# A change to a kernel

A Trainium2 kernel in raw Bass. Each change is traced through the code before it is run; then its result is given, and at the end why.

## The inputs

From the reference program:

~~~python
D_MODEL = 2048
BATCH = 1
SEQ = 256
DEPTH = 1
CHUNK = 64
N_MEM = 256
N_BRANCH = 3
D_CONV = D_MODEL // 2
CONV_WIDTH = 31
ATTN_HEAD_DIM = 64
D_ATTN = D_MODEL // 2
N_ATTN_HEADS = D_ATTN // ATTN_HEAD_DIM
LEFT_CHUNKS = 8
BAND = LEFT_CHUNKS + 1
MAX_REL = 256
N_MEM_HEADS = 4
D_MEM = D_MODEL // 2
MEM_HEAD_DIM = D_MEM // N_MEM_HEADS
D_FF = ((8 * D_MODEL // 3 + 255) // 256) * 256
FFN_CONV_WIDTH = 3
D_IN = 2 * D_CONV + 3 * D_ATTN + D_MEM + N_BRANCH * D_MODEL
SPLITS = (2 * D_CONV, 2 * D_CONV + 3 * D_ATTN, 2 * D_CONV + 3 * D_ATTN + D_MEM)
EPS = 1e-6
NEG_INF = -1e30
HEAD_DIM = 64
N_MIXERS = 4
HEADS_PER_MIXER = 8
GROUP_WIDTH = HEADS_PER_MIXER * HEAD_DIM
MIX_WIDTH = N_MIXERS * GROUP_WIDTH
N_HEADS_TOTAL = N_MIXERS * HEADS_PER_MIXER
SCALE = HEAD_DIM ** -0.5
REL_BUCKETS = 32
REL_MAX_DIST = 2048
DILATED_CONFIGS = ((128, 1), (512, 4), (2048, 16))
SWA_WINDOW = 128
SWA_KV_HEADS = 2
MOBA_BLOCK = 256
MOBA_TOPK = 3
NSA_KV_HEADS = 2
NSA_CMP_BLOCK = 32
def setup_inputs(seed=0):
    out = dict(first_inputs(seed))
    for name, value in second_inputs(seed + 1).items():
        if name != "x":
            out[name + "_2"] = value
    return out
def setup_inputs(seed=0):
    import zlib
    import numpy as np
    out = dict(_drawn_inputs(seed))
    spreads = {}
    factors = {'mem_norm_g': 7.987,
     'gate_b': 2.787,
     'conv_b': 2.804,
     'conv_ln_b': 5.496,
     'rel_bias': 4.691,
     'ffn_conv_b': 2.709,
     'norm1_g_2': 8.0,
     'norm2_g_2': 3.362,
     'nsa_pe_k_2': 8.0,
     'nsa_cmp_w1_k_2': 2.932,
     'nsa_cmp_w2_k_2': 2.779,
     'sinks_2': 64.0,
     'mix_norm_g_2': 8.0,
     'final_g_2': 7.968}
    for name, (base, spread) in spreads.items():
        noise = np.random.default_rng([zlib.crc32(name.encode()), seed]).standard_normal(out[name].shape)
        drawn = base * np.exp(spread * noise) if base else spread * noise
        out[name] = __import__('jax').numpy.asarray(drawn.astype(out[name].dtype))
    for name, factor in factors.items():
        out[name] = (out[name] * factor).astype(out[name].dtype)
    return out
~~~

## The kernel

This version passes the check below. Parts that the changes do not touch are left out, as marked.

~~~python
from contextlib import ExitStack, contextmanager
import numpy as np
import concourse.bass as bass
from concourse import mybir
F32 = mybir.dt.float32
F32R = mybir.dt.float32r
U32 = mybir.dt.uint32
ALU = mybir.AluOpType
ACT = mybir.ActivationFunctionType
AX = mybir.AxisListType
P = 128
S = 256
D = 2048
DC = D // P
HALF = D // 2
HC = HALF // P
TAPS = 31
PAD = TAPS - 1
# ... lines 19 to 21 left out
NE = 16
EPS = 1e-6
NEG = -1e30
NCMP = (S - 32) // 16 + 1
RAW = 4
SPL = 4
AHEAD = SPL - 1
POOLC = 75
SCRATCH = 2048
POOL_AT = SCRATCH + 128
# ... lines 32 to 38 left out
    for _, n, who in PHASES:
# ... lines 40 to 45 left out
NT = len(OWN)
BASE = {}
_at = 0
# ... lines 49 to 63 stand in the diff
          ("norm1_g", 16), ("norm2_g", 16), ("mix2_g", 16), ("final2_g", 16), ("gate_b", 48),
          ("conv_b", 8), ("ln_g", 8), ("ln_b", 8), ("ada_b", 96),
          ("fconv_w", 3 * 88), ("fconv_b", 88), ("conv_w", TAPS * 8)]
# ... lines 67 to 72 left out
class Tile:
    def __init__(self, k, i=None, n=0, body=None):
        self.k, self.i, self.n, self.body = k, i, n, k if body is None else body
    def __add__(self, m):
        return Tile(self.k + m, self.i, self.n, self.body)
    def plus(self, value, slope):
        return value if self.i is None else value + slope * self.i
    def count(self):
        return self.plus(self.k + 1, self.n)
    def emptied(self, who):
        if self.i is None:
            return OWN[:max(self.k + 1, 0)].count(who)
        each = OWN[self.body:self.body + self.n].count(who)
        if each == 0:
            return OWN[:self.k + 1 + self.n].count(who)
        return OWN[:self.k + 1 + self.n].count(who) - each + each * self.i
# ... lines 89 to 103 left out
def wait(eng, sem, value):
    if not isinstance(value, int) or value > 0:
        eng.wait_ge(sem, value)
# ... lines 107 to 152 left out
    out, at = [], 0
    for kind, _, c in SECOND:
        out.append(at)
        at = at if (kind == "quad" and c < 3) or (kind == "three" and c < 2) else 1 - at
# ... lines 157 to 180 left out
    return sum(bias_dmas(x) for x in ALL_UNITS[u % 2:u + 1:2])
# ... lines 182 to 192 left out
for _name, _ in NORMS:
# ... lines 194 to 209 left out
def build(nc, tiles, ada_tiles, x_d, mem_d, params_d, crow_d, rel_rev, onehot_d, maskrow_d, ident_d,
          cmpmask_d, tab_d, sinks_d, rbias_d, router_d, gd_d, w2_d, pe_d, grp_d, tri_d, out, fbias_d):
    with ExitStack() as ctx:
        def sb(name, shape, dt=F32):
            return ctx.enter_context(nc.sbuf_tensor(name, shape, dt))
# ... lines 215 to 219 left out
        xw_hi = nc.alloc_sbuf_tensor_at("xw_hi", [P, DC, P], F32R, offset=POOL_AT + 16 * 1024)
        xw_lo = nc.alloc_sbuf_tensor_at("xw_lo", [P, DC, P], F32R, offset=POOL_AT + 24 * 1024)
# ... lines 222 to 227 left out
        h_hi = sb("h_hi", [P, 4, S], F32R)
# ... lines 229 to 231 left out
        ident = sb("ident", [P, P])
        small = sb("small", [P, 912])
        rstd = sb("rstd", [P, S])
        var = sb("var", [P, S])
        mod = sb("mod", [P, 96])
        scale1 = sb("scale1", [P, DC])
        scale2 = sb("scale2", [P, DC])
        ada_acc = sb("ada_acc", [P, ADA_EACH])
# ... lines 240 to 246 stand in the diff
        psP = psY[:, 2, :]
        psO = psY[:, 3, :]
# ... lines 249 to 252 left out
        hi_done, lo_done, used = sem("tile_hi_done"), sem("tile_lo_done"), sem("tile_multiplied")
        emptied = {"A": sem("sums_emptied_act"), "D": sem("sums_emptied_dve")}
        L = {n: sem(f"loaded_{n}") for n in
             ("par", "par_mem", "mem0", "mem1", "mem2", "mem3", "x", "x_again", "ident", "tables", "sinks", "cmp", "gd", "router", "crow")}
        names = ["ones_set", "squares_ready", "sums_part", "variance_ready", "std_ready", "normed_ready",
# ... lines 258 to 261 left out
                 "bias_rows_stored", "gd_hi", "gd_lo", "gd_sums", "gd_sigmoid", "gd_turned", "gd_ready", "cmp_in", "cmp_hi", "cmp_lo",
                 "cmp_gelu", "cmp_tanh", "cmp_gelu_turned", "cmp_gelu_copied", "cmp_out", "cmp_ready", "cv_silu", "router_hi",
# ... lines 264 to 270 stand in the diff
        W = {n: sem(n) for n in names}
        pieces_landed = [[sem(f"first_piece{k}_{p}") for p in range(4)] for k in range(2)]
        bias_landed = [sem(f"bias_landed{i}") for i in range(2)]
        ada_landed = [sem(f"ada_landed{i}") for i in range(3)]
        def pc(name, j=None, n=1):
            at, width = PCOL[name]
            if j is None:
                return par[:, at:at + width]
            return par[:, at + j:at + j + n] if isinstance(j, int) else par[:, bass.ds(j + at, n)]
        def chunks(a, n):
            return pool[:, a:a + n, :]
        def flat(a, n):
            return pool[:, a:a + n, :].rearrange("p c s -> p (c s)")
        X, MEMX, KM, VM = 0, 16, 32, 40
        QM, Q, CV = 48, 56, 64
        K, V = 16, 24
# ... lines 287 to 291 left out
        H = 32
        ADA, CROW = (0, 8, 62), 52
        US, YS, HF = 20, 25, 48
        LANE, GAIN_SQ, FINAL_LANE, GAIN_LANE = 72, 62, 70, 71
        VAR2, RSTD2 = 16, 17
        PRE = 0
        KP, SQM, GSIG, RSIG = 30, 24, 62, 63
# ... lines 299 to 301 left out
        ES, COMBR, YS2, PERM, PT, TRI = 52, 56, 60, 68, 71, 74
        XT = 0
        GDRAW, RRAW = 60, 60
        slots = flat(CV, 11)[:, 0:(HC + 1) * (S + PAD)].rearrange("p (c s) -> p c s", c=HC + 1)
# ... lines 306 to 318 left out
        zero = col(1)
# ... lines 320 to 324 left out
        w8, m8, g8 = col(8), col(16), col(16)
        score, emask, picked = col(2 * NE), col(2 * NE), col(2 * NE)
        pair, gi2, one_hot, gid, best = col(8), col(2), col(8), col(4), col(4)
        cw, cw_big, cw_sum, in_group, rank8, rank, key = col(8), col(8), col(2), col(8), col(8), col(2), col(6)
        cs = col(12)
        rcol = col(2)
        iota = col(NE)
# ... lines 332 to 336 left out
        def _(sp):
# ... lines 338 to 344 left out
            def load_bias(units, u, at, scratch):
# ... lines 346 to 348 left out
                wait(sp, W["max_ready"], at + u - 1)
# ... lines 350 to 366 left out
            for g in range(4):
                sp.dma_start(chunks(MEMX + 4 * g, 4), mem_d[:, 4 * g:4 * g + 4, :]).then_inc(L[f"mem{g}"], 16)
# ... lines 369 to 374 left out
            for n in range(4, 24):
                load_tile(Tile(BASE["glu"] + n))
                if n == 6:
                    sp.wait_ge(W["masks_set"], 1)
# ... lines 379 to 381 left out
            def load_ada(j, slot, i=None):
                if i is None:
                    wait(sp, W["ada_done"], j - 2)
                else:
                    sp.wait_ge(W["ada_done"], i * ADA_EACH + (j - 2))
                sp.dma_start(flat(ADA[slot], 8), ada_tiles[j if i is None else i * ADA_EACH + j])\
                    .then_inc(ada_landed[slot], 16)
            sp.wait_ge(W["act_lo_ready"], split_end("ffn"))
# ... lines 390 to 401 left out
            with sp.Fori(0, G1 - 2) as i:
                ffn_loads(Tile(f0 + 12, i, 12), i, None)
            ffn_loads(Tile(f0 + 12 * (G1 - 1)), None, G1 - 2)
            for n in range(len(SECOND)):
                load_tile(Tile(BASE["two"] + n))
                for u in ticks_at(n - 6, 0, N_UNITS) + ticks_at(n - 6, 1, N_UNITS):
                    if u == 0:
# ... lines 409 to 415 stand in the diff
                    t = Tile(at + k)
# ... lines 417 to 428 stand in the diff
            sp.wait_ge(W["output_stored"], 128)
        @block.scalar
        def _(act):
            def split(t):
                if t.i is None and t.k >= NT:
                    return
                wait(act, used, (t + -SPL).count())
                act.wait_ge(landed[t.k % RAW], t.plus(16 * (t.k // RAW + (t.k % RAW > 1)), 16 * (t.n // RAW)))
                nc.scalar.activation(w_hi[:, t.k % SPL, :], raw[:, t.k % RAW, :], ACT.Copy).then_inc(hi_done, 1)
# ... lines 438 to 447 left out
            def linear(name, n, dest, scale, peeled=0):
                with act.Fori(0, (n - peeled) // 4) as i:
                    for k in range(4):
                        t = Tile(BASE[name] + peeled + k, i, 4)
                        split(t + AHEAD)
                        nc.scalar.activation(pool[:, bass.ds(i * 4 + (dest + peeled + k), 1), :], lower_sums(t), ACT.Copy,
                                             scale=scale).then_inc(W["lower_copied"], 1)
            def token_sums(t, s, dest, scale=None):
                act.wait_ge(used, (t + 3).count())
                for tt in range(2):
                    ins = nc.scalar.activation(pool[:, dest:dest + 4, tt * P:tt * P + P],
                                               psT[:, s, tt * 512:tt * 512 + 512].rearrange("p (c s) -> p c s", c=4),
                                               ACT.Copy if scale is None else ACT.Identity,
                                               scale=1.0 if scale is None else scale[:, tt:tt + 1])
# ... lines 462 to 479 left out
            def square(name, g, src, sq=SQ):
                at = SQ_AT[name] + g
                wait(act, W["sums_part"], at - 1)
                nc.scalar.activation(chunks(sq + 4 * (at % 2), 4), (cv[:, 4 * g:4 * g + 4, :] if name == "lnvar" else chunks(src + 4 * g, 4)),
                                     ACT.Square).then_inc(W["squares_ready"], 1)
            def group_squares(name, g, src, sq):
                if g == 0:
                    wait(act, W["sums_part"], SQ_AT[name])
# ... lines 488 to 800 left out
            for n, (kind, dest, x) in enumerate(SECOND):
# ... lines 802 to 828 left out
                elif kind == "rows":
                    act.wait_ge(used, t.count())
                    sums = psT[:, SLOT2[n], 0:S]
                    if dest - K2 in SECOND_KEYS:
                        nc.scalar.activation(pool[:, dest, :], sums, ACT.Identity, bias=zero, scale=upper_half)
                        nc.scalar.activation(pool[:, SECOND_KEYS[dest - K2], :], sums, ACT.Identity, bias=zero,
                                             scale=lower_half).then_inc(emptied["A"], 1)
                    else:
                        nc.scalar.activation(pool[:, dest, :], sums, ACT.Copy, scale=x).then_inc(emptied["A"], 1)
# ... lines 838 to 844 left out
            act.wait_ge(used, BASE["moe"] - 12)
            nc.scalar.activation(hflat[:, 0:256], flat(RRAW, 1)[:, 0:256], ACT.Copy).then_inc(W["router_hi"], 1)
            for g in range(4):
                if g < 3:
                    act.wait_ge(emptied["D"], OWN[:BASE["moe"] - 3 + g].count("D"))
                    group_squares("norm2", g, H, SQ)
                for c in range(4 * g, 4 * g + 4):
                    if g == 3:
                        if c < 15:
                            act.wait_ge(W["tail_chunk"], 3 + c - 11)
                        else:
                            act.wait_ge(emptied["D"], OWN[:BASE["moe"]].count("D"))
                        last_square("norm2", c - 12, H, SQ)
                    nc.scalar.activation(pool[:, PRE + c, :], pool[:, H + c, :], ACT.Identity, bias=zero,
                                         scale=scale2[:, c:c + 1]).then_inc(W["pre_ready"], 1)
            std("norm2")
            act.wait_ge(used, BASE["moe"])
            nc.scalar.activation(ident_r[:, :], ident[:, :], ACT.Copy).then_inc(W["ident_r_set"], 1)
            hi_shifted("norm2", PRE, mod[:, 48:64])
            act.wait_ge(W["router_sums"], 1)
            nc.scalar.activation(pool[0:NE, RSIG, :], psO[0:NE, 0:S], ACT.Sigmoid).then_inc(W["router_sigmoid"], 1)
# ... lines 866 to 870 left out
            for k in range(AHEAD):
                split(Tile(BASE["moe"] + k))
            act.wait_ge(W["perms_turned"], 1)
            pairs = psS.rearrange("p a b -> p (a b)")
            nc.scalar.activation(flat(PT, 3), pairs[:, 0:3 * S], ACT.Copy)
            nc.scalar.activation(cs, pairs[:, 3 * S:3 * S + 12], ACT.Copy).then_inc(W["perms_copied"], 1)
# ... lines 877 to 942 stand in the diff
            def idle_products(n, into=None):
                for _ in range(n):
                    nc.tensor.matmul(psS[:, 1, 0:P] if into is None else into, ones[:, :], ones[:, :],
                                     start=True, stop=True)
            def begin(t):
                pe.wait_ge(lo_done, t.count())
                for who in "AD":
                    wait(pe, emptied[who], (t + -2).emptied(who))
            def three(ps_out, w, x_hi, x_lo, k, first, last):
                slot = w.k % SPL
                wh, wl = w_hi[:, slot, k * P:k * P + P], w_lo[:, slot, k * P:k * P + P]
# ... lines 954 to 959 left out
            def both(dst, w, a, k, first, last):
                slot = w.k % SPL
                wh, wl = w_hi[:, slot, k * P:k * P + P], w_lo[:, slot, k * P:k * P + P]
# ... lines 963 to 1110 left out
                                last = nc.tensor.matmul(dst[:, 0:NCMP], q, keys_c[unit["half"]], start=True, stop=True)
# ... lines 1112 to 1428 left out
            narrow_turned(NE, RSIG).then_inc(W["router_turned"], 1)
# ... lines 1430 to 1460 left out
            def weights(t, at, n):
                slot = t.k % SPL
                return w_hi[:, slot, at:at + n], w_lo[:, slot, at:at + n]
            def big_part(t, part, j):
                for n in range(4):
                    dst = psT[:, part, S * n:S * n + S]
                    for i in range(4):
                        k = 4 * j + i
                        wh, wl = weights(t, 512 * i + P * n, P)
# ... lines 1470 to 1473 left out
            def window_part(t, part, j, half):
                dst = psT[:, part, 512 * half:512 * half + 512]
                for i in range(4):
                    k = 4 * j + i
                    wh, wl = weights(t, 512 * i, 512)
                    nc.tensor.matmul(dst, xw_hi[:, k, :], wh, start=k == 0, stop=False)
# ... lines 1480 to 1485 stand in the diff
                pe.wait_ge(lo_done, t.count())
                if k == 0:
# ... lines 1488 to 1528 stand in the diff
                    dst = psY[:, 2 * (n % 2) + c // 2, S * (c % 2):S * (c % 2) + S]
                    for k in range(4):
# ... lines 1531 to 1570 stand in the diff
            step = Tally(W["dve_step"])
            def link(ins):
                dve.wait_ge(step.sem, step.add(ins))
            def lo(t):
                if t.i is None and t.k >= NT:
                    return
                dve.wait_ge(hi_done, t.count())
                nc.vector.tensor_tensor(w_lo[:, t.k % SPL, :], raw[:, t.k % RAW, :],
                                        w_hi[:, t.k % SPL, :].bitcast(F32), ALU.subtract).then_inc(lo_done, 1)
# ... lines 1580 to 2123 left out
            dve.wait_ge(W["pre_ready"], 32)
# ... lines 2125 to 2142 left out
            for n, (a, b) in enumerate([(0, 1), (0, 2), (0, 3), (1, 2), (1, 3), (2, 3)]):
                into = by_tile(pair) if n else by_tile(g8)[:, :, 0:4]
                link(nc.vector.tensor_tensor(into, member[:, :, a, :], member[:, :, b, :], ALU.add))
# ... lines 2146 to 2148 left out
            link(nc.vector.tensor_copy(gi2, idx[:, :, 0]))
            nc.vector.tensor_tensor(by_tile(one_hot), per_row(iota[:, 0:4], 4), per_tile(gi2, 4), ALU.is_equal)\
                .then_inc(W["one_hot"], 1)
# ... lines 2152 to 2163 stand in the diff
            nc.vector.reduce_sum(rank, by_tile(rank8), AX.X)
            link(nc.vector.tensor_scalar(emask, emask, -NEG, NEG, ALU.mult, ALU.add))
            nc.vector.scalar_tensor_tensor(key.rearrange("p (s t) -> p s t", t=2), rank.unsqueeze(1).to_broadcast([P, 3, 2]),
# ... lines 2167 to 2171 left out
            link(nc.vector.tensor_tensor(by_tile(picked), per_row(iota, NE), per_tile(by_tile(best)[:, :, 1], NE),
                                         ALU.is_equal))
# ... lines 2174 to 2177 left out
            link(nc.vector.reciprocal(cw_sum, cw_sum))
            link(nc.vector.tensor_tensor(by_tile(cw), by_tile(cw), per_tile(cw_sum, 4), ALU.mult))
# ... lines 2180 to 2190 stand in the diff
                dve.wait_ge(W["expert_silu"], e + 1)
                if s == 0:
                    link(nc.vector.tensor_tensor(flat(HF, 4), psT[:, 1, :], flat(ES, 4), ALU.mult))
# ... lines 2194 to 2251 stand in the diff
                y = chunks(PRE + 2 * p, 2)
                nc.vector.tensor_tensor(y, y, rstd[:, :].unsqueeze(1).to_broadcast([P, 2, S]), ALU.mult)\
                    .then_inc(W["final_ready"], 1)
        @block.gpsimd
        def _(pl):
# ... lines 2257 to 2266 left out
            def link(ins):
                pl.wait_ge(step.sem, step.add(ins))
# ... lines 2269 to 2285 left out
            pl.dma_start(grp, grp_d[:, 0:NE]).then_inc(L["sinks"], 16)
            pl.dma_start(iota, grp_d[:, NE:2 * NE]).then_inc(L["sinks"], 16)
# ... lines 2288 to 2295 left out
            ins.then_inc(W["masks_set"], 1)
            attend(MEM_UNITS, 0, SC1)
            attend(LOCAL_UNITS, 4, SC1)
            for c in range(1, HC):
                pl.wait_ge(W["conv_done"], c + 1)
                wait(pl, W["conv_lane"], c - 1)
# ... lines 2302 to 2312 left out
            pl.dma_start(chunks(H, DC), x_d).then_inc(L["x_again"], 16)
# ... lines 2314 to 2387 left out
        up, dn = up.reshape(n, 8, P, 2048), dn.reshape(n, 4, P, 2048)
# ... lines 2389 to 2398 left out
    up = cut(a["w_up"][0], 16, 1)
    two = a["w_in_2"][0]
    o = np.cumsum([0, 512, 512, 512, 512, 128, 128, 512, 512, 512, 512, 128, 128, 128, 128, 128, 128, 24])
    part = [two[:, o[n]:o[n + 1]] for n in range(17)]
# ... lines 2403 to 2463 left out
~~~

## The check

Each version is built for the chip and then run in the instruction-level simulator with its race detector on. The run must end, and the outputs must be finite and agree with the reference within bounds. A version can fail by a data race, a semaphore race, a deadlock, NaN or inf, wrong values, a read of memory that it has not written, or a refusal by the build. The simulator fills memory that was never written with NaN and refuses most reads of bytes that still belong to an earlier tile.

## Change 1, to the kernel above

~~~diff
--- before.py
+++ after.py
@@ -49,15 +49,34 @@
 for _name, _n, _ in PHASES:
     BASE[_name] = _at
     _at += _n
-EXPERTS = [(0, 0)]
-for _s in range(1, 4):
-    EXPERTS += [(_s, _j) for _j in range(4)] + [(0, _s)]
+EXPERTS = [(0, 0), (1, 0), (1, 1), (1, 2), (1, 3), (0, 1), (3, 0), (3, 1), (0, 2), (3, 2), (3, 3), (0, 3),
+           (2, 0), (2, 1), (2, 2), (2, 3)]
+GATHERED_BY = {0: 1, 1: 3, 3: 2}
+GATHERED_AS = {1: 1, 3: 2, 2: 3}
+SCATTERED_BY = {1: 1, 3: 3}
+HT = 64
 def gate_at(e):
     return BASE["moe"] + (12 * e - 4 if e else 0)
 def up_at(e):
+    if e == NE - 1:
+        return BASE["moe"] + 12 * e
     return BASE["moe"] + (12 * e + 4 if e else 4)
 def down_at(e):
-    return BASE["moe"] + (12 * e + 12 if e < NE - 1 else 12 * NE - 4)
+    return BASE["moe"] + (12 * e + 12 if e < NE - 2 else 12 * e + 16 if e == NE - 2 else 12 * NE - 4)
+def bigs(e):
+    return sum(s == 0 for s, _ in EXPERTS[:e])
+def opens(e):
+    s, j = EXPERTS[e]
+    return j == 0 or (s == 3 and j == 2)
+def closes(e):
+    s, j = EXPERTS[e]
+    return j == 3 or (s == 3 and j == 1)
+def stages():
+    out = [("gate", 0), ("up", 0)]
+    for e in range(1, NE - 1):
+        out += [("gate", e), ("down", e - 1), ("up", e)]
+    return out + [("gate", NE - 1), ("up", NE - 1), ("down", NE - 2), ("down", NE - 1)]
+STAGES = stages()
 def turned(e):
     return sum(s > 0 for s, _ in EXPERTS[:e + 1])
 PARAMS = [("mem_norm_g", 16), ("mix_norm_g", 16), ("ffn_norm_g", 16), ("final_norm_g", 16),
@@ -240,7 +259,6 @@
         gain1 = sb("gain1", [P, DC])
         idx = sb("idx", [P, 2, 8], U32)
         idx_big = sb("idx_big", [P, 8], U32)
-        gid_u = sb("gid_u", [P, 4], U32)
         psT = ps("psT", [P, 2, 1024])
         psY = ps("psY", [P, 4, 512])
         psS = psY[:, 0:2, :]
@@ -264,7 +282,8 @@
                  "router_lo", "router_sums", "router_sigmoid", "router_turned", "one_hot", "group_counts", "group_ids", "ident_r_set",
                  "tokens_turned", "tokens_copied", "perms_ready", "perms_turned", "rows_ready", "perms_copied",
                  "rows_copied", "gathered", "window_hi", "window_lo", "expert_silu", "expert_hidden",
-                 "expert_turned", "expert_down", "group_out", "output_stored", "final_ready", "masks_set", "c_act",
+                 "expert_turned", "expert_down", "group_out", "group_added",
+                 "gate_lower", "gate_whole", "up_lower", "scattered", "output_stored", "final_ready", "masks_set", "c_act",
                  "mean_sums", "lanes_added", "ffn_lower", "ffn_y", "gates_half", "lower_copied", "lower_pairs", "gated_product", "gate_done", "glu_done", "wo_added", "pool_step", "last_squares", "gain_squares", "gain_lanes",
                  "gain_last_squares", "gain_sums", "rstd_ready", "normed_pairs", "tail_chunk",
                  "carried", "pre_ready", "rstd_columns", "rstd_columns_copied", "conv_lane", "centred_lane", "first_hi", "first_lo"]
@@ -409,7 +428,7 @@
                         sp.wait_ge(W["bias_rows_stored"], 16)
                     load_bias(SECOND_UNITS, u, 20, SC2)
             sp.wait_ge(W["group_ids"], 1)
-            group = [sp.value_load(gid_u[0:1, s:s + 1], min_val=0, max_val=3) for s in range(4)]
+            group = [sp.value_load(idx_big[0:1, s:s + 1], min_val=0, max_val=3) for s in range(4)]
             def load_expert(at, e, part):
                 s, j = EXPERTS[e]
                 for k in range(4):
@@ -417,12 +436,13 @@
                     wait(sp, lo_done, (t + -RAW).count())
                     sp.dma_start(raw[:, t.k % RAW, :], tiles[group[s] * 48 + (BASE["moe"] + 12 * j + 4 * part + k)])\
                         .then_inc(landed[t.k % RAW], 16)
-            for e in range(NE):
-                load_expert(gate_at(e), e, 0)
-                if e:
-                    load_expert(down_at(e - 1), e - 1, 2)
-                load_expert(up_at(e), e, 1)
-            load_expert(down_at(NE - 1), NE - 1, 2)
+            for stage, e in STAGES:
+                if stage == "gate":
+                    load_expert(gate_at(e), e, 0)
+                elif stage == "up":
+                    load_expert(up_at(e), e, 1)
+                else:
+                    load_expert(down_at(e), e, 2)
             for p in range(8):
                 sp.wait_ge(W["final_ready"], p + 1)
                 sp.dma_start(out[:, 2 * p:2 * p + 2, :], chunks(PRE + 2 * p, 2)).then_inc(W["output_stored"], 16)
@@ -877,66 +897,99 @@
             act.wait_ge(W["rows_ready"], 1)
             nc.scalar.activation(flat(COMBR, 4), psY[:, 2:4, :].rearrange("p a b -> p (a b)"), ACT.Copy)\
                 .then_inc(W["rows_copied"], 1)
+            def half_of(j):
+                return slice(512 * (j % 2), 512 * (j % 2) + 512)
             def expert_silu(e):
                 s, j = EXPERTS[e]
                 act.wait_ge(used, gate_at(e) + 4)
                 wait(act, W["expert_hidden"], e)
                 if s == 0:
-                    ins = nc.scalar.activation(flat(ES, 4), psT[:, 0, :], ACT.Silu)
+                    nc.scalar.activation(flat(ES, 4), psT[:, 0, :], ACT.Silu).then_inc(W["expert_silu"], 1)
+                elif s < 3:
+                    nc.scalar.activation(flat(ES, 2), psT[:, 0, half_of(j)], ACT.Silu).then_inc(W["expert_silu"], 1)
                 else:
-                    ins = nc.scalar.activation(flat(ES, 2), psT[:, 0, 512 * (j % 2):512 * (j % 2) + 512], ACT.Silu)
-                ins.then_inc(W["expert_silu"], 1)
+                    nc.scalar.activation(flat(ES + 2, 2)[0:HT, :], psT[HT:P, 0, half_of(j)], ACT.Copy)\
+                        .then_inc(W["gate_lower"], 1)
+            def folded_silu(e):
+                act.wait_ge(W["gate_whole"], EXPERTS[e][1] + 1)
+                nc.scalar.activation(flat(ES, 2)[0:HT, :], flat(ES + 2, 2)[0:HT, :], ACT.Silu)\
+                    .then_inc(W["expert_silu"], 1)
+            def up_lower_rows(e):
+                act.wait_ge(used, up_at(e) + 4)
+                nc.scalar.activation(flat(HF + 2, 2)[0:HT, :], psT[HT:P, 1, half_of(EXPERTS[e][1])], ACT.Copy)\
+                    .then_inc(W["up_lower"], 1)
             def expert_hi(e):
                 s, j = EXPERTS[e]
-                if e:
+                if 0 < e < NE - 1:
                     act.wait_ge(used, down_at(e - 1) + 4)
+                at = 512 if e == NE - 1 else 0
                 if s == 0:
                     act.wait_ge(W["expert_hidden"], e + 1)
                     ins = nc.scalar.activation(h_hi[:, :, :], chunks(HF, 4), ACT.Copy)
+                elif s < 3:
+                    act.wait_ge(W["expert_turned"], turned(e))
+                    ins = nc.scalar.activation(hflat[:, at:at + 512], psT[:, 1, half_of(j)], ACT.Copy)
                 else:
                     act.wait_ge(W["expert_turned"], turned(e))
-                    ins = nc.scalar.activation(hflat[:, 0:512], psT[:, 1, 512 * (j % 2):512 * (j % 2) + 512], ACT.Copy)
+                    ins = nc.scalar.activation(hflat[:, 0:512].rearrange("p (c t) -> p c t", c=4)[:, :, 0:HT],
+                                               psT[:, 1, half_of(j)].rearrange("p (c t) -> p c t", c=4)[:, :, 0:HT],
+                                               ACT.Copy)
                 ins.then_inc(W["hidden_hi"], 1)
             def window_hi(s):
+                n = P if s < 3 else HT
                 for b in range(4):
-                    act.wait_ge(W["gathered"], 4 * s - 3 + b)
-                    nc.scalar.activation(xw_hi[:, 4 * b:4 * b + 4, :].rearrange("p c s -> p (c s)"), psY[:, b, :],
+                    act.wait_ge(W["gathered"], 4 * GATHERED_AS[s] - 3 + b)
+                    nc.scalar.activation(xw_hi[:, 4 * b:4 * b + 4, 0:n],
+                                         psY[:, b, :].rearrange("p (c t) -> p c t", c=4)[:, :, 0:n],
                                          ACT.Copy).then_inc(W["window_hi"], 1)
-            for e in range(NE):
+            def group_sums(e, n):
+                act.wait_ge(used, down_at(e) + n + 1)
+                nc.scalar.activation(flat(YS2 + 2 * n, 2), psY[:, n, :], ACT.Copy).then_inc(W["group_out"], 1)
+            for stage, e in STAGES[:-1]:
                 s, j = EXPERTS[e]
-                for k in range(4):
-                    if k == 2 and e:
-                        expert_hi(e - 1)
-                    split(Tile(gate_at(e) + k + AHEAD))
-                expert_silu(e)
-                if e:
-                    last_s, last_j = EXPERTS[e - 1]
+                if stage == "gate":
                     for k in range(4):
-                        split(Tile(down_at(e - 1) + k + AHEAD))
-                        if last_s and last_j == 3:
-                            act.wait_ge(used, down_at(e - 1) + k + 1)
-                            nc.scalar.activation(flat(YS2 + 2 * k, 2), psY[:, k, :], ACT.Copy)\
-                                .then_inc(W["group_out"], 1)
-                for k in range(4):
-                    if k == 2 and s == 0 and j < 3:
-                        window_hi(j + 1)
-                    split(Tile(up_at(e) + k + AHEAD))
-            expert_hi(NE - 1)
+                        if k == 0 and e and EXPERTS[e - 1][0] == 3:
+                            up_lower_rows(e - 1)
+                        if k == 2 and e:
+                            expert_hi(e - 1)
+                        split(Tile(gate_at(e) + k + AHEAD))
+                    expert_silu(e)
+                elif stage == "down":
+                    for k in range(4):
+                        if k == 2 and e == NE - 2:
+                            expert_hi(NE - 1)
+                        split(Tile(down_at(e) + k + AHEAD))
+                        if k == 1 and EXPERTS[e + 1][0] == 3:
+                            folded_silu(e + 1)
+                        if EXPERTS[e] in ((1, 3), (3, 1)):
+                            group_sums(e, k)
+                else:
+                    for k in range(4):
+                        if k == 2 and s == 0 and j in GATHERED_BY:
+                            window_hi(GATHERED_BY[j])
+                        split(Tile(up_at(e) + k + AHEAD))
             split(Tile(NT - 1))
             nc.scalar.activation(warm_root, zero, ACT.Sqrt)
+            def final_gain(c):
+                nc.scalar.activation(pool[:, PRE + c, :], pool[:, H + c, :], ACT.Identity, bias=zero,
+                                     scale=pc("final2_g", c)).then_inc(W["pre_ready"], 1)
+            for n in range(3):
+                group_sums(NE - 1, n)
             for g in range(4):
                 if g < 3:
-                    act.wait_ge(W["expert_down"], 12 + g + 1)
+                    act.wait_ge(W["expert_down"], 16 + g + 1)
                     group_squares("final2", g, H, HF)
+                    if g == 1:
+                        group_sums(NE - 1, 3)
                 for c in range(4 * g, 4 * g + 4):
                     if g == 3:
                         if c < 15:
                             act.wait_ge(W["tail_chunk"], 6 + c - 11)
                         else:
-                            act.wait_ge(W["expert_down"], 16)
+                            act.wait_ge(W["expert_down"], 20)
                         last_square("final2", c - 12, H, HF)
-                    nc.scalar.activation(pool[:, PRE + c, :], pool[:, H + c, :], ACT.Identity, bias=zero,
-                                         scale=pc("final2_g", c)).then_inc(W["pre_ready"], 1)
+                    final_gain(c)
             std("final2")
         @block.tensor
         def _(pe):
@@ -1480,6 +1533,19 @@
                     nc.tensor.matmul(dst, xw_hi[:, k, :], wl, start=False, stop=False)
                     last = nc.tensor.matmul(dst, xw_lo[:, k, :], wh, start=False, stop=k == DC - 1)
                 last.then_inc(used, 1)
+            def stacked(dst, x, wh, wl, first, end):
+                if not end:
+                    nc.tensor.matmul(dst, x, wh, start=first, stop=False)
+                    return nc.tensor.matmul(dst[0:HT], x[:, 0:HT], wl, start=False, stop=False)
+                nc.tensor.matmul(dst[0:HT], x[:, 0:HT], wl, start=False, stop=False)
+                return nc.tensor.matmul(dst, x, wh, start=False, stop=True)
+            def stacked_part(t, part, j, half):
+                dst = psT[:, part, 512 * half:512 * half + 512]
+                for i in range(4):
+                    k = 4 * j + i
+                    wh, wl = weights(t, 512 * i, 512)
+                    last = stacked(dst, xw_hi[:, k, :], wh, wl, k == 0, k == DC - 1)
+                last.then_inc(used, 1)
             def expert_part(e, part, k):
                 s, j = EXPERTS[e]
                 t = Tile((up_at(e) if part else gate_at(e)) + k)
@@ -1488,41 +1554,50 @@
                     wait(pe, W["expert_hidden"] if part else W["expert_silu"], e)
                 if s == 0:
                     big_part(t, part, k)
-                else:
-                    if part == 0:
-                        pe.wait_ge(W["window_lo"], 4 * s - 3 + k if j == 0 else 4 * s)
-                    window_part(t, part, k, j % 2)
+                    return
+                if part == 0:
+                    g = 4 * GATHERED_AS[s]
+                    pe.wait_ge(W["window_lo"], g - 3 + k if j == 0 else g)
+                (window_part if s < 3 else stacked_part)(t, part, k, j % 2)
             def turn(e):
-                half = EXPERTS[e][1] % 2
+                s, j = EXPERTS[e]
+                half, n = j % 2, P if s < 3 else HT
                 pe.wait_ge(W["expert_hidden"], e + 1)
                 for c in range(4):
-                    last = nc.tensor.transpose(psT[:, 1, 512 * half + P * c:512 * half + P * c + P],
-                                               flat(HF, 2)[:, P * c:P * c + P], ident[:, :])
+                    at = 512 * half + P * c
+                    last = nc.tensor.transpose(psT[:, 1, at:at + n], flat(HF, 2)[0:n, P * c:P * c + P], ident[0:n, 0:n])
                 last.then_inc(W["expert_turned"], 1)
             def window_down(e, n):
-                s, j = EXPERTS[e]
+                s = EXPERTS[e][0]
                 t = Tile(down_at(e) + n)
                 pe.wait_ge(lo_done, t.count())
                 if n == 0:
                     pe.wait_ge(W["hidden_lo"], G1 + e + 1)
-                    pe.wait_ge(W["expert_down"], 4 * s)
+                    pe.wait_ge(W["expert_down"], 4 * bigs(e))
                 for c in range(4):
                     wh, wl = weights(t, 512 * c, 512)
-                    xh, xl = hh[:, P * c:P * c + P], hl[:, P * c:P * c + P]
-                    nc.tensor.matmul(psY[:, n, :], xh, wh, start=j == 0 and c == 0, stop=False)
+                    at = P * c + (512 if e == NE - 1 else 0)
+                    xh, xl = hh[:, at:at + P], hl[:, at:at + P]
+                    first, end = opens(e) and c == 0, closes(e) and c == 3
+                    if s == 3:
+                        last = stacked(psY[:, n, :], xh, wh, wl, first, end)
+                        continue
+                    nc.tensor.matmul(psY[:, n, :], xh, wh, start=first, stop=False)
                     nc.tensor.matmul(psY[:, n, :], xh, wl, start=False, stop=False)
-                    last = nc.tensor.matmul(psY[:, n, :], xl, wh, start=False, stop=j == 3 and c == 3)
+                    last = nc.tensor.matmul(psY[:, n, :], xl, wh, start=False, stop=end)
                 last.then_inc(used, 1)
             def big_down(e, n):
                 j = EXPERTS[e][1]
                 t = Tile(down_at(e) + n)
+                s = SCATTERED_BY.get(j)
                 pe.wait_ge(lo_done, t.count())
                 if n == 0:
-                    wait(pe, W["group_out"], 4 * j)
-                    if e == NE - 1:
-                        idle_products(12, psY[:, 3, 0:P])
+                    if j == 3:
+                        pe.wait_ge(W["group_added"], 4)
+                    else:
+                        wait(pe, W["group_out"], 4 * j)
                     pe.wait_ge(W["hidden_lo"], G1 + e + 1)
-                    pe.wait_ge(W["window_lo"], 4 * min(j + 1, 3))
+                    pe.wait_ge(W["window_lo"], (4, 8, 8, 12)[j])
                 else:
                     wait(pe, W["expert_down"], 4 * j + n - 1)
                 for c in range(4):
@@ -1531,40 +1606,60 @@
                         wh, wl = weights(t, 512 * k + P * c, P)
                         nc.tensor.matmul(dst, wh, h_hi[:, k, :], start=k == 0, stop=False)
                         nc.tensor.matmul(dst, wh, h_lo[:, k, :], start=False, stop=False)
-                        last = nc.tensor.matmul(dst, wl, h_hi[:, k, :], start=False, stop=k == 3 and j == 0)
-                    if j:
+                        last = nc.tensor.matmul(dst, wl, h_hi[:, k, :], start=False, stop=k == 3 and s is None)
+                    if s:
                         last = nc.tensor.matmul(dst, flat(YS2, 8)[:, P * (4 * n + c):P * (4 * n + c) + P],
-                                                pool[:, PT + j - 1, :], start=False, stop=True)
+                                                pool[:, PT + s - 1, :], start=False, stop=True)
                 last.then_inc(used, 1)
+            def scatter(n):
+                pe.wait_ge(W["group_out"], 8 + n + 1)
+                if n > 1:
+                    pe.wait_ge(W["expert_down"], 16 + n - 1)
+                for c in range(4):
+                    last = nc.tensor.matmul(psT[:, n % 2, S * c:S * c + S],
+                                            flat(YS2, 8)[:, P * (4 * n + c):P * (4 * n + c) + P],
+                                            pool[:, PT + 1, :], start=True, stop=True)
+                    if c % 2:
+                        last.then_inc(W["scattered"], 1)
             def gather(s):
+                n = P if s < 3 else HT
                 if s == 1:
                     pe.wait_ge(W["perms_copied"], 1)
                     pe.wait_ge(W["rows_copied"], 1)
+                elif s == 3:
+                    pe.wait_ge(W["group_out"], 4)
                 else:
-                    pe.wait_ge(W["group_out"], 4 * s - 4)
+                    pe.wait_ge(W["group_added"], 4)
                 for b in range(4):
                     for c in range(4):
                         for tt in range(2):
-                            last = nc.tensor.matmul(psY[:, b, P * c:P * c + P],
+                            last = nc.tensor.matmul(psY[:, b, P * c:P * c + n],
                                                     flat(XT + 8 * tt, 8)[:, P * (4 * b + c):P * (4 * b + c) + P],
-                                                    pool[:, PERM + s - 1, tt * P:tt * P + P], start=tt == 0, stop=tt == 1)
+                                                    pool[:, PERM + s - 1, tt * P:tt * P + n], start=tt == 0, stop=tt == 1)
                     last.then_inc(W["gathered"], 1)
             pe.wait_ge(W["tokens_copied"], 8)
-            for e in range(NE):
+            for stage, e in STAGES[:-1]:
                 s, j = EXPERTS[e]
-                for k in range(4):
-                    expert_part(e, 0, k)
-                    if k == 1 and e and EXPERTS[e - 1][0]:
-                        turn(e - 1)
-                if e:
+                if stage == "gate":
+                    for k in range(4):
+                        expert_part(e, 0, k)
+                        if k == 1 and e and EXPERTS[e - 1][0]:
+                            turn(e - 1)
+                elif stage == "down":
                     for n in range(4):
-                        (window_down if EXPERTS[e - 1][0] else big_down)(e - 1, n)
-                for k in range(4):
-                    expert_part(e, 1, k)
-                    if k == 1 and s == 0 and j < 3:
-                        gather(j + 1)
+                        (window_down if s else big_down)(e, n)
+                        if n == 1 and e == NE - 2:
+                            turn(NE - 1)
+                else:
+                    for k in range(4):
+                        expert_part(e, 1, k)
+                        if k == 1 and s == 0 and j in GATHERED_BY:
+                            gather(GATHERED_BY[j])
             for n in range(4):
-                big_down(NE - 1, n)
+                window_down(NE - 1, n)
+                if n:
+                    scatter(n - 1)
+            scatter(3)
             run_sums("final2", HF, 56, psF)
         @block.vector
         def _(dve):
@@ -2152,12 +2247,11 @@
             link(nc.vector.tensor_tensor(by_tile(emask), per_row(grp, NE), per_tile(gi2, NE), ALU.is_equal))
             link(nc.vector.tensor_tensor(score, score, emask, ALU.mult))
             dve.wait_ge(W["group_counts"], 1)
-            link(nc.vector.tensor_copy(w8[:, 0:4], psP[:, 0:4]))
+            link(nc.vector.scalar_tensor_tensor(w8[:, 0:4], psP[:, 0:4], 4.0, iota[:, 0:4], ALU.mult, ALU.subtract))
             link(nc.vector.max(m8[:, 0:8], w8))
-            link(nc.vector.max_index(idx_big[:, :], m8[:, 0:8], w8))
-            link(nc.vector.tensor_copy(gid[:, 0:1], idx_big[:, 0:1]))
-            link(nc.vector.scalar_tensor_tensor(gid[:, 1:4], iota[:, 0:3], gid[:, 0:1], iota[:, 0:3], ALU.is_ge, ALU.add))
-            nc.vector.tensor_copy(gid_u[:, :], gid).then_inc(W["group_ids"], 1)
+            nc.vector.max_index(idx_big[:, :], m8[:, 0:8], w8).then_inc(W["group_ids"], 1)
+            dve.wait_ge(W["group_ids"], 1)
+            link(nc.vector.tensor_copy(gid, idx_big[:, 0:4]))
             nc.vector.tensor_tensor(rank8, psP[:, 4:12], one_hot, ALU.mult)
             link(nc.vector.tensor_tensor(in_group.rearrange("p (s t) -> p s t", t=2), gid.unsqueeze(2).to_broadcast([P, 4, 2]),
                                          gi2.unsqueeze(1).to_broadcast([P, 4, 2]), ALU.is_equal))
@@ -2180,11 +2274,22 @@
             nc.vector.tensor_tensor(by_tile(cw_big), by_tile(cw), per_tile(in_group[:, 0:2], 4), ALU.mult)
             for s in range(3):
                 for tt in range(2):
-                    ins = nc.vector.tensor_scalar(pool[:, PERM + s, tt * P:tt * P + P], flat(TRI, 1)[:, 0:P],
-                                                  key[:, 2 * s + tt:2 * s + tt + 1], None, ALU.is_equal)
+                    slots = pool[:, PERM + s, tt * P:tt * P + P]
+                    numbers = flat(TRI, 1)[:, 0:P]
+                    if s == 2:
+                        slots = slots.rearrange("p (h t) -> p h t", h=2)
+                        numbers = flat(TRI, 1)[:, 0:HT].unsqueeze(1).to_broadcast([P, 2, HT])
+                    ins = nc.vector.tensor_scalar(slots, numbers, key[:, 2 * s + tt:2 * s + tt + 1], None, ALU.is_equal)
             ins.then_inc(W["perms_ready"], 1)
             for k in range(AHEAD):
                 lo(Tile(BASE["moe"] + k))
+            def half_of(j):
+                return slice(512 * (j % 2), 512 * (j % 2) + 512)
+            def gate_rows(e):
+                j = EXPERTS[e][1]
+                dve.wait_ge(W["gate_lower"], j + 1)
+                lower = flat(ES + 2, 2)[0:HT, :]
+                nc.vector.tensor_tensor(lower, psT[0:HT, 0, half_of(j)], lower, ALU.add).then_inc(W["gate_whole"], 1)
             def expert_hidden(e):
                 s, j = EXPERTS[e]
                 dve.wait_ge(used, up_at(e) + 4)
@@ -2194,58 +2299,93 @@
                     nc.vector.tensor_tensor(chunks(HF, 4), chunks(HF, 4),
                                             pool[:, COMBR + j, :].unsqueeze(1).to_broadcast([P, 4, S]), ALU.mult)\
                         .then_inc(W["expert_hidden"], 1)
+                elif s < 3:
+                    nc.vector.scalar_tensor_tensor(flat(HF, 2), psT[:, 1, half_of(j)],
+                                                   cs[:, 4 * s - 4 + j:4 * s - 3 + j], flat(ES, 2), ALU.mult, ALU.mult)\
+                        .then_inc(W["expert_hidden"], 1)
                 else:
-                    nc.vector.scalar_tensor_tensor(flat(HF, 2), psT[:, 1, 512 * (j % 2):512 * (j % 2) + 512],
-                                                   cs[:, 4 * s - 4 + j:4 * s - 3 + j], flat(ES, 2), ALU.mult, ALU.mult)\
+                    dve.wait_ge(W["up_lower"], j + 1)
+                    lower = flat(HF + 2, 2)[0:HT, :]
+                    link(nc.vector.tensor_tensor(lower, psT[0:HT, 1, half_of(j)], lower, ALU.add))
+                    nc.vector.scalar_tensor_tensor(flat(HF, 2)[0:HT, :], lower, cs[0:HT, 8 + j:9 + j],
+                                                   flat(ES, 2)[0:HT, :], ALU.mult, ALU.mult)\
                         .then_inc(W["expert_hidden"], 1)
             def expert_lo(e):
                 s, j = EXPERTS[e]
                 dve.wait_ge(W["hidden_hi"], G1 + e + 1)
+                at = 512 if e == NE - 1 else 0
                 if s == 0:
                     ins = nc.vector.tensor_tensor(h_lo[:, :, :], chunks(HF, 4), h_hi[:, :, :].bitcast(F32), ALU.subtract)
+                elif s < 3:
+                    ins = nc.vector.tensor_tensor(hl[:, at:at + 512], psT[:, 1, half_of(j)], hh[:, at:at + 512],
+                                                  ALU.subtract)
                 else:
-                    ins = nc.vector.tensor_tensor(hl[:, 0:512], psT[:, 1, 512 * (j % 2):512 * (j % 2) + 512], hh[:, 0:512],
-                                                  ALU.subtract)
+                    ins = nc.vector.tensor_tensor(
+                        h_hi[:, :, :].rearrange("p c s -> p (c s)")[:, 0:512].rearrange("p (c t) -> p c t", c=4)[:, :, HT:P],
+                        psT[:, 1, half_of(j)].rearrange("p (c t) -> p c t", c=4)[:, :, 0:HT],
+                        hh[:, 0:512].rearrange("p (c t) -> p c t", c=4)[:, :, 0:HT], ALU.subtract)
                 ins.then_inc(W["hidden_lo"], 1)
             def window_lo(s):
+                n = P if s < 3 else HT
                 for b in range(4):
-                    dve.wait_ge(W["window_hi"], 4 * s - 3 + b)
-                    nc.vector.tensor_tensor(xw_lo[:, 4 * b:4 * b + 4, :].rearrange("p c s -> p (c s)"), psY[:, b, :],
-                                            xw_hi[:, 4 * b:4 * b + 4, :].rearrange("p c s -> p (c s)").bitcast(F32),
-                                            ALU.subtract).then_inc(W["window_lo"], 1)
+                    dve.wait_ge(W["window_hi"], 4 * GATHERED_AS[s] - 3 + b)
+                    into = xw_lo[:, 4 * b:4 * b + 4, :] if s < 3 else xw_hi[:, 4 * b:4 * b + 4, HT:P]
+                    nc.vector.tensor_tensor(into, psY[:, b, :].rearrange("p (c t) -> p c t", c=4)[:, :, 0:n],
+                                            xw_hi[:, 4 * b:4 * b + 4, 0:n].bitcast(F32), ALU.subtract)\
+                        .then_inc(W["window_lo"], 1)
             def expert_add(e, n):
                 dve.wait_ge(used, down_at(e) + n + 1)
                 for c in range(4):
                     h = pool[:, H + 4 * n + c, :]
                     ins = nc.vector.scalar_tensor_tensor(h, psY[:, 2 * (n % 2) + c // 2, S * (c % 2):S * (c % 2) + S],
                                                          mod[:, 80 + 4 * n + c:81 + 4 * n + c], h, ALU.mult, ALU.add)
-                    if e == NE - 1 and n == 3 and c < 3:
+                ins.then_inc(W["expert_down"], 1)
+            def group_add(e, n):
+                dve.wait_ge(used, down_at(e) + n + 1)
+                y = flat(YS2 + 2 * n, 2)
+                nc.vector.tensor_tensor(y, psY[:, n, :], y, ALU.add).then_inc(W["group_added"], 1)
+            def scattered_add(n):
+                for c in range(4):
+                    if c % 2 == 0:
+                        dve.wait_ge(W["scattered"], 2 * n + c // 2 + 1)
+                    h = pool[:, H + 4 * n + c, :]
+                    ins = nc.vector.scalar_tensor_tensor(h, psT[:, n % 2, S * c:S * c + S],
+                                                         mod[:, 80 + 4 * n + c:81 + 4 * n + c], h, ALU.mult, ALU.add)
+                    if n == 3 and c < 3:
                         ins.then_inc(W["tail_chunk"], 1)
                 ins.then_inc(W["expert_down"], 1)
             dve.wait_ge(W["perms_copied"], 1)
             dve.wait_ge(W["rows_copied"], 1)
-            for e in range(NE):
+            for stage, e in STAGES[:-1]:
                 s, j = EXPERTS[e]
-                for k in range(4):
-                    if k == 2 and e:
-                        expert_lo(e - 1)
-                    lo(Tile(gate_at(e) + k + AHEAD))
-                    if k == 0 and e:
-                        expert_hidden(e - 1)
-                if e:
+                if stage == "gate":
                     for k in range(4):
-                        lo(Tile(down_at(e - 1) + k + AHEAD))
-                        if EXPERTS[e - 1][0] == 0:
-                            expert_add(e - 1, k)
-                for k in range(4):
-                    if k == 2 and s == 0 and j < 3:
-                        window_lo(j + 1)
-                    lo(Tile(up_at(e) + k + AHEAD))
-            expert_hidden(NE - 1)
-            expert_lo(NE - 1)
+                        if k == 2 and e:
+                            expert_lo(e - 1)
+                        lo(Tile(gate_at(e) + k + AHEAD))
+                        if k == 0 and e:
+                            expert_hidden(e - 1)
+                    if s == 3:
+                        gate_rows(e)
+                elif stage == "down":
+                    for k in range(4):
+                        if k == 2 and e == NE - 2:
+                            expert_lo(NE - 1)
+                        lo(Tile(down_at(e) + k + AHEAD))
+                        if k == 0 and e == NE - 2:
+                            expert_hidden(NE - 1)
+                        if s == 0:
+                            expert_add(e, k)
+                        if EXPERTS[e] == (3, 3):
+                            group_add(e, k)
+                else:
+                    for k in range(4):
+                        if k == 2 and s == 0 and j in GATHERED_BY:
+                            window_lo(GATHERED_BY[j])
+                        lo(Tile(up_at(e) + k + AHEAD))
             lo(Tile(NT - 1))
             for n in range(4):
-                expert_add(NE - 1, n)
+                scattered_add(n)
             root("final2", D, psF)
             dve.wait_ge(W["pre_ready"], 48)
             for p in range(8):
~~~

### Trace

1. Hunks in order.
- Tables: EXPERTS reordered; `up_at`, `down_at` altered; new `bigs`, `opens`, `closes`, STAGES.
- `gid_u` removed; SP loads ids from `idx_big`. New semaphores `group_added`, `gate_lower`, `gate_whole`, `up_lower`, `scattered`.
- SP: loads follow STAGES.
- ACT: 64-row folding for group 3 (ES+2, HF+2), upper `hflat` half for expert 15, `group_sums` into YS2, new tail.
- PE: `stacked`, narrow `turn` and `gather`, revised psY waits, `scatter` into psT.
- DVE: sorted group ids, doubled PERM for group 3, `gate_rows`, `group_add`, `scattered_add`.

2. Tile positions. EXPERTS has 1+4+1+2+1+2+1+4 = 16 entries. Relative to moe, gate 14 is 164, down 13 is 168, up 14 is 172, gate 15 is 176, up 15 is 180, down 14 is 12*14+16 = 184, and down 15 is 188 to 191. STAGES visits them in that order on every queue. ACT and DVE, three ahead, reach 184+3+3 = 190, and `Tile(NT - 1)` supplies 191. No tile is skipped or doubled.

3. Does 64 rows hold group 3? `w8 = 4*count - iota` gives four distinct values, so `max_index` sorts the groups by size. With 256 tokens, the second group has at most 128 tokens, the third at most 85 and the smallest at most 64. The fill of `w8[:, 4:8]` is left out; any group with a token scores at least 1. `max_index` increments `group_ids`, and both SP and DVE wait on it before reading `idx_big`. Each quantity stays within its window.

4. Arithmetic of `stacked`. The operand holds hi in columns 0:64 and lo in 64:128. The full product with wh opens all 128 rows; `x[:, 0:HT]` with wl adds to rows 0:64. At k = 15 the full product comes last with stop. The Trainium skill's PSUM page says a matmul without `first_mm` adds where the bit is set; the opening full matmul sets it in all four quadrants. For gate and up, rows 64:128 are folded onto 0:64. For down, PERM for group 3 is written in both halves through the broadcast, so its transpose matches both halves and the scatter adds them. The product is hi*wh + lo*wh + hi*wl.

5. Folding the gate, e = 6 (3,0). ACT waits `used` gate 6 + 4 and `expert_hidden` 6, then copies psT[64:128] into ES+2 and raises `gate_lower` to 1. DVE waits for 1, adds psT[0:64], and raises `gate_whole`. ACT's `folded_silu(6)` runs in down 5 at k = 1, waits for `gate_whole` 1, and raises `expert_silu` to 7. Before that silu, ACT has issued splits through down 5 + 4, so PE is not starved. For e = 10, j = 3 both counts reach 4. The next gate waits for `expert_silu` e+1 before overwriting psT part 0.

6. Folding up. `up_lower_rows(6)` waits for up 6 + 4. Could `expert_lo(5)` still read HF+2? PE's down 5 waited for its `hidden_lo`, and up 6 follows down 5. For e = 7, PE's up waits for `expert_hidden` 7, closing the read of HF+2 by expert 6. DVE waits for `up_lower` j+1, then links its add before the product. `turn` waits for `expert_hidden`, so it cannot strike either PSUM reader.

7. Windows. Gathers run as 1, 3, 2, so `gathered` and `window_lo` reach 4, 8, 12 and GATHERED_AS agrees. Gather 3 (up 5) waits for `group_out` 4, set when group 1's sums are copied. Gather 2 (up 11) waits for `group_added` 4. PE matmuls complete in program order per the Trainium skill's tensor page, so older xw_hi readers are done when `gathered` rises. `big_down` waits for 4, 8, 8, 12, freeing psY for j = 0, 1 and 3. The `stacked_part` waits for e = 6 are 5, 6, 7, 8, matching one psY bank per k.

8. YS2. Group 1 is copied at e = 4 and read by big_down j = 1. The first half of group 3 is copied at e = 7, after PE passed down 7. `big_down` j = 2 waits for `group_out` 8 and reads no YS2. `group_add` at e = 10 follows `used` of down 10, which follows that PE wait, so the ACT write is ordered transitively. `big_down` j = 3 waits for `group_added` 4 and uses PT+2. The expert_down waits from `bigs` are 4, 8, 12, 16 for e = 1, 6, 9, 12.

9. Expert 15 before down 14. Transposes of 14 sit in half 0 of psT part 1, while up 15 writes half 1: different banks. Hidden 14 uses hflat 0:512, hidden 15 uses 512:1024. ACT reaches `expert_hi(15)` at k = 2 of down 14 and needs PE's `turn(15)` after n = 1; that needs tiles 184 and 185, while DVE has issued lo through 188. `expert_hidden(15)` needs `used` 184, available after up 15. No cycle.

10. Tail. scatter(0) writes psT part 0 after window_down(15,1), and its silu reader is behind `expert_hidden` 16. Part 1 readers are behind `hidden_lo` G1+16. scatter(2) waits for `expert_down` 17 and scatter(3) for 18, releasing the two parts. `scattered` rises per bank: n = 0 gives 1, 2 and n = 3 gives 7, 8, matching DVE's waits. ACT issues group_sums 0 to 2 first, then 3 after squares g = 1. Those squares need only `expert_down` 18, hence scatter(1) and `group_out` 10. The rest of `group_squares` is left out. tail_chunk still gains three.

11. Does `run_sums("final2", HF, 56, psF)` overwrite psT part 0 while scattered_add(2) reads it? If psF lay there, no printed wait before it needs `expert_down` 19. In psY, `group_out` 12 has freed every bank. The definition of psF is left out, so this stays a risk rather than a finding.

12. The DVE body now assigns `slots`, a name also bound in `build`. An earlier direct use inside that function would fail in Python at build. No printed DVE line uses it; the convolution lines are left out.

13. New operands: ACT moves partitions 64:128 to 0:64, starting at quadrant boundaries. DVE folds with one PSUM input. `ident[0:64, 0:64]` fits a 64-row transpose. Each is allowed by the printed engine rules.

14. Every printed new access has an ordering line. The riskiest is the scatter into psT, closed by `expert_down` 16+n-1 and `group_out` 8+n+1. The residual risks are the unprinted psF (a data race) and `slots` (a build failure). The forecast is a pass.

Verdict before the run: it passes the check (chance of passing: 70 in 100).

### Result

The version passed the check. It also gave the right result on a Trainium2 chip.

## Why change 1 passed

A near version failed with a data race:

~~~text
PsumBankConflict: PSUM bank conflict (core 0): DVE READ(psT) and the earlier PE WRITE(psT) both use PSUM bank 0, partitions 0-31, and nothing orders them: the earlier instruction is PE instruction #17182 and engine DVE is only synchronized with PE instructions through #17181.
Prior Instruction I-18727 :  PE Matmult out=[dt.float32@psT_set+256:[[2048, 128], [1, 256]]] in=[dt.float32@pool_set+18432:[[19200, 128], [1, 256]], dt.float32@pool_set+15488:[[19200, 128], [1, 128]]] start_tensor_calc=True stop_tensor_calc=True tile_size=(128, 128) tile_position=(0, 0)  update:S[scattered]++1
[cut]
~~~

From that version to this one:

~~~diff
--- before.py
+++ after.py
@@ -1617,6 +1617,9 @@
                     pe.wait_ge(W["expert_down"], 16 + n - 1)
                 for c in range(4):
-                    nc.tensor.matmul(psT[:, n % 2, S * c:S * c + S], flat(YS2, 8)[:, P * (4 * n + c):P * (4 * n + c) + P],
-                                     pool[:, PT + 1, :], start=True, stop=True).then_inc(W["scattered"], 1)
+                    last = nc.tensor.matmul(psT[:, n % 2, S * c:S * c + S],
+                                            flat(YS2, 8)[:, P * (4 * n + c):P * (4 * n + c) + P],
+                                            pool[:, PT + 1, :], start=True, stop=True)
+                    if c % 2:
+                        last.then_inc(W["scattered"], 1)
             def gather(s):
                 n = P if s < 3 else HT
@@ -2344,5 +2347,6 @@
             def scattered_add(n):
                 for c in range(4):
-                    dve.wait_ge(W["scattered"], 4 * n + c + 1)
+                    if c % 2 == 0:
+                        dve.wait_ge(W["scattered"], 2 * n + c // 2 + 1)
                     h = pool[:, H + 4 * n + c, :]
                     ins = nc.vector.scalar_tensor_tensor(h, psT[:, n % 2, S * c:S * c + S],
~~~

The place most easily broken is the hand-over of psT from `scatter` to `scattered_add`. One part of psT is 1024 fp32, two 2 KiB banks, so chunks c = 0 and 1 share a bank, as do c = 2 and 3.

In the near version each matmul raised `scattered`, and DVE waited for `4 * n + c + 1`. At n = 0, c = 0 it passed at 1, while PE was free to write c = 1 in the same bank.

The message fits: the PE write is at `psT_set+256`, which is c = 1. Its inputs `pool_set+15488` (60·256 + 128) and `pool_set+18432` (72·256) are YS2 at n = 0, c = 1 and `PT + 1`. DVE was synchronized only through #17181, against #17182. The DVE access is cut off; it is likely the c = 0 read.

Here `if c % 2` raises the semaphore after both chunks of a bank, and DVE waits for `2 * n + c // 2 + 1` before c = 0 and c = 2. While DVE reads one bank, `scatter` may then write only other banks: the second bank of the same part, or the other part of psT. Reuse of a part is held by `expert_down`, `16 + n - 1`. The deciding rule, from the message and the Trainium skill's PSUM page, is that ordering goes by bank and quadrant, not by address.

The trace in hindsight. Step 10 decided it: "`scattered` rises per bank", with 1, 2 for n = 0 and 7, 8 for n = 3, recounted correctly. Step 14 names the scatter as the riskiest access but cites the waits that guard reuse and input, not the `c % 2` pairing that the near run isolates. Step 3 left the fill of `w8[:, 4:8]` open, step 10 the rest of `group_squares`, step 11 the place of `psF` and step 12 earlier uses of `slots`; the pass shows that none of them breaks this run. Step 13 allows the ACT copy from partitions 64:128 to 0:64 without a printed rule on that shift; the simulator and the chip both accepted it.

To carry over. When a change lets one engine read PSUM chunk by chunk while PE still fills later chunks, work out the bank of each chunk and check that the semaphore rises only after the last write PE makes to that bank.
